# A change to a kernel

A Trainium2 kernel in raw Bass. Each change is traced through the code before it is run; then its result is given, and at the end why.

## The inputs

From the reference program:

~~~python
D_MODEL = 2048
BATCH = 1
SEQ = 256
DEPTH = 1
CTX_LEN = 256
GRID_W = 64
HEAD_DIM = 128
ATT_W = (3 * D_MODEL) // 4
N_Q_HEADS = ATT_W // HEAD_DIM
N_KV_HEADS = 4
Q_PER_KV = N_Q_HEADS // N_KV_HEADS
KV_W = N_KV_HEADS * HEAD_DIM
FNET_W = D_MODEL // 4
N_FNET_GROUPS = 4
FNET_GROUP = FNET_W // N_FNET_GROUPS
ROPE_THETA = 10000.0
ROPE_AXIS_DIM = HEAD_DIM // 2
ROPE_NFREQ = ROPE_AXIS_DIM // 2
Q_BLOCK = 128
EPS = 1e-6
OFF_Q = 0
OFF_K = OFF_Q + ATT_W
OFF_V = OFF_K + KV_W
OFF_ZA = OFF_V + KV_W
OFF_UB = OFF_ZA + ATT_W
OFF_ZB = OFF_UB + FNET_W
OFF_GA = OFF_ZB + FNET_W
OFF_GB = OFF_GA + D_MODEL
IN_W = OFF_GB + D_MODEL
R_ZA = 0
R_UB = OFF_UB - OFF_ZA
R_ZB = OFF_ZB - OFF_ZA
R_GA = OFF_GA - OFF_ZA
R_GB = OFF_GB - OFF_ZA
SB_HEADS = 16
SB_HEAD_DIM = 128
SB_BLOCK = 128
GDN_HEADS = 16
GDN_K_DIM = 128
GDN_V_DIM = 128
GDN_CONV = 4
GDN_CHUNK = 64
D_FF = -(-8 * D_MODEL // (3 * 256)) * 256
D_SB = SB_HEADS * SB_HEAD_DIM
D_GDN_K = GDN_HEADS * GDN_K_DIM
def setup_inputs(seed=0):
    out = dict(first_inputs(seed))
    for name, value in second_inputs(seed + 1).items():
        if name != "x":
            out[name + "_2"] = value
    return out
def setup_inputs(seed=0):
    import zlib
    import numpy as np
    out = dict(_drawn_inputs(seed))
    spreads = {}
    factors = {'ctx': 3.473,
     'b_ada': 8.0,
     'norm_g': 8.0,
     'q_norm_g': 8.0,
     'k_norm_g': 8.0,
     'final_g': 5.395,
     'b_mod_2': 2.756,
     'norm1_w_2': 8.0,
     'q_norm_w_2': 26.307,
     'k_norm_w_2': 28.749,
     'o_norm_w_2': 8.0,
     'norm2_w_2': 8.0}
    for name, (base, spread) in spreads.items():
        noise = np.random.default_rng([zlib.crc32(name.encode()), seed]).standard_normal(out[name].shape)
        drawn = base * np.exp(spread * noise) if base else spread * noise
        out[name] = __import__('jax').numpy.asarray(drawn.astype(out[name].dtype))
    for name, factor in factors.items():
        out[name] = (out[name] * factor).astype(out[name].dtype)
    return out
~~~

## The kernel

This version passes the check below. Parts that the changes do not touch are left out, as marked.

~~~python
from collections import deque
from contextlib import ExitStack
import numpy as np
import concourse.bass as bass
from concourse import mybir
ACT = mybir.ActivationFunctionType
ALU = mybir.AluOpType
AX = mybir.AxisListType
F32 = mybir.dt.float32
F32R = mybir.dt.float32r
BF16 = mybir.dt.bfloat16
I32 = mybir.dt.int32
EPS = 1e-6
QS = 128 ** -0.5
NR, NH, NL = 7, 5, 4
HEADS = 5
S_PLACE = (1, 7), (1, 7), (2, 7), (2, 15), (3, 7), (3, 11), (3, 15), (4, 11), (4, 15), (4, 15)
V_LATE, Z_LATE = 1, 1
R_Q, R_GATE, R_OUT, R_MIX, R_PROJ, R_FF = 1.08, 1.08, 1.05, 0.3, 1.0, 1.0
CALLS = 4
MARGIN = 0.2
AHEAD = 3
LOADS = 8
C_C, C_CC, C_C2, C_BADA, C_NG, C_FG, C_BMOD, C_N1, C_N2 = 0, 16, 32, 48, 96, 112, 128, 224, 240
C_QG, C_KG, C_QN, C_KN, C_ON, C_SEL, C_EPS, C_CONV = 256, 257, 258, 259, 260, 261, 263, 264
N_COLS = C_CONV + 192
M_SX, M_AX, M_SC, M_AC, M_GATE, M_MOD, M_A1, M_A2 = 0, 1, 2, 3, 4, 5, 11, 12
K_ID, K_ONE, K_CT, K_ST, K_DFT, K_CS = 0, 128, 256, 512, 768, 1792
N_K1 = 2048
K_TRI, K_TRII, K_MASK, K_M1, K_MNEG, K_SBM = 256, 384, 512, 896, 1024, 1280
N_K2 = 1408
class Count:
    def __init__(self, handle):
        self.handle, self.value = handle, 0
    def add(self, n, when):
        self.value += n
        return [(self, self.value, when)]
def expected(tokens):
    return max((t[2] for t in tokens), default=0.0)
class Queue:
    def __init__(self, done):
        self.ops, self.done, self.seen, self.time = [], done, {}, 0.0
    def wait(self, tokens):
        self.time = max(self.time, expected(tokens))
        for count, value, _ in tokens:
            if self.seen.get(count, 0) < value:
                self.seen[count] = value
                self.ops.append((count, value))
    def put(self, fn, needs, tell=True, cost=0.1):
        self.wait(needs)
        self.time += cost
        if not tell:
            self.ops.append(fn)
            return None
        count = self.done
        self.ops.append(lambda e: fn(e).then_inc(count.handle, 1))
        return count.add(1, self.time + 0.12)
    def mark(self):
        return [(self.done, self.done.value, self.time)]
    def play(self, e):
        for op in self.ops:
            if isinstance(op, tuple):
                e.wait_ge(op[0].handle, op[1])
            else:
                op(e)
class Store:
    def __init__(self, items, reserve=0):
        self.free = deque((x, []) for x in items)
        self.reserve = reserve
        self.leaving, self.left = [], []
    def take(self):
        while len(self.free) <= self.reserve:
            yield None
        return self.free.popleft()
    def give(self, item, tokens):
        to = self.left if any(item is x for x in self.leaving) else self.free
        to.append((item, tokens))
    def retire(self, items):
        self.leaving = items
        old, self.free = self.free, deque()
        for x in old:
            self.give(*x)
def block_kernel(nc, src, out):
    es = ExitStack()
    sem = lambda name: Count(es.enter_context(nc.semaphore(name)))
# ... lines 86 to 88 left out
    RAW = [place(f"raw{i}", [128, 1024], F32, at + 4096 * i) for i in range(NR)]
    at += 4096 * NR
    HI = [place(f"whi{i}", [128, 1024], F32R, at + 4096 * i) for i in range(NH)]
    at += 4096 * NH
    LO = [place(f"wlo{i}", [128, 1024], F32R, at + 4096 * i) for i in range(NL)]
    at += 4096 * NL
    a_h = at
    H = place("act_hi", [128, 2, 16, 256], F32R, at)
    at += 32768
    L = place("act_lo", [128, 2, 16, 256], F32R, at)
    at += 32768
    a_c = at
    XC = place("xc", [128, 16, 512], F32, a_c)
    KT = place("k_t", [128, 4, 512], F32, a_c)
    V = place("v_tok", [128, 4, 512], F32, a_c + 8192)
    PB = [place(f"prob{i}", [128, 2, 512], F32, a_c + 16384 + 4096 * i) for i in range(2)]
    PTB = [place(f"prob_t{i}", [128, 4, 256], F32, a_c + 24576 + 4096 * i) for i in range(2)]
    MH = place("m_hi", [128, 16, 256], F32R, a_c)
    ML = place("m_lo", [128, 16, 256], F32R, a_c + 16384)
    XS = place("xs", [128, 16, 256], F32, a_h + 16384)
    TX2 = [place(f"tx2_{i}", [128, 512], F32, a_c + 2048 * i) for i in range(4)]
    TX = [place(f"tx{i}", [128, 256], F32, a_c + 8192 + 1024 * i) for i in range(8)]
    MA = place("merge_a", [128, 16, 256], F32, a_c)
    OB = place("out_b", [128, 16, 256], F32, a_c + 16384)
    HR = place("h_res", [128, 16, 256], F32, a_c + 16384)
    FH = place("ff_hi", [128, 6, 256], F32R, a_c)
    FL = place("ff_lo", [128, 6, 256], F32R, a_c + 6144)
    at += 32768
    ACC = place("acc", [128, 2048], F32, at)
# ... lines 118 to 121 left out
    KB = place("kb", [128, 256], BF16, a_k + 1024 + 4 * (N_K2 - 256))
    at += 8192
    COLS = place("cols", [128, N_COLS], F32, at)
    at += 4 * N_COLS
    MOD = place("mod", [128, 16, 16], F32, at)
    at += 1024
    ONER = place("one_r", [128, 128], F32R, at + 384)
    CS = place("c_split", [128, 16, 4], F32R, at)
    CA = place("c_act", [128, 2, 16], F32, at + 256)
    TRIR = place("tri_r", [128, 128], F32R, at + 384 + 512)
    at += 384 + 1024
    BETA = place("beta", [128, 2, 16], F32, at)
    G = place("g", [128, 2, 16], F32, at + 128)
    GB = place("g_bias", [128, 3, 16], F32, at + 256)
    EA = place("ea", [128, 16], F32, at + 448)
    DTB = place("dtb", [128, 16], F32, at + 512)
    at += 576
    SM = [place(f"small{i}", [128, 8], F32, at + 32 * i) for i in range(32)]
# ... lines 140 to 143 left out
    def rounded(tile):
        return next(r for t, r in zip(T2 + TX2, T2R) if t is tile)
# ... lines 146 to 148 left out
    PS = [es.enter_context(nc.psum_tensor(f"ps{i}", [128, 512], F32)) for i in range(8)]
    spill = src["spill"]
    scratch = src["scratch"]
    PE, AC, DV, GP, SP = (Queue(sem(n)) for n in ("pe", "act", "dve", "pool", "sp"))
    raw_in = [sem(f"raw_in{i}") for i in range(NR)]
    banks = Store(PS)
# ... lines 155 to 160 left out
    ones = K1[:, K_ONE:K_ONE + 128]
    one = K1[:, K_ONE:K_ONE + 1]
    col = lambda i, n=1: COLS[:, i:i + n]
    eps = col(C_EPS)
    def k2(i, n=128):
        return K2[:, i - 256:i - 256 + n]
    def size(x):
        n = 1
        for d in x.shape[1:]:
            n *= d
        return n
    table = ["tanh"]
    def ln_table():
        if table[0] != "ln":
            table[0] = "ln"
            AC.put(lambda e: e.preload_act_table_set("natural_log_exp_and_others"), [], tell=False, cost=1.28)
    def act(o, i, func, needs, scale=1.0, bias=None, accum=None):
        kw = {"scale": scale}
        load = 0.0
        if func == ACT.Ln:
            ln_table()
        elif func == ACT.Tanh and table[0] != "tanh":
            table[0], load = "tanh", 1.28
        if bias is not None:
            kw["bias"] = bias
        if accum is not None:
            kw["accum_out"] = accum
        return AC.put(lambda e: e.activation(o, i, func, **kw), needs, cost=load + 0.08 + size(o) / 1200 + 0.09 * (not isinstance(scale, float)))
    def copy(o, i, needs, scale=1.0):
        return act(o, i, ACT.Copy, needs, scale=scale)
    def copy_v(o, i, needs):
        return DV.put(lambda e: e.tensor_copy(o, i), needs, cost=0.09 + size(o) * 0.00104)
    def tt(o, a, b, op, needs, q=None):
        return (q or DV).put(lambda e: e.tensor_tensor(o, a, b, op), needs, cost=(0.15 if q else 0.09) + size(o) * (0.0021 if q else 0.00104))
    def ts(o, a, s1, op0, needs, s2=None, op1=None, q=None):
        cost = (0.16 if q else 0.08) + size(o) * (0.0009 if q else 0.0008)
        if op1 is None:
            return (q or DV).put(lambda e: e.tensor_scalar(o, a, s1, None, op0), needs, cost=cost)
        return (q or DV).put(lambda e: e.tensor_scalar(o, a, s1, s2, op0, op1), needs, cost=cost)
    def stt(o, a, s, b, op0, op1, needs, accum=None):
        kw = {} if accum is None else {"accum_out": accum}
        return DV.put(lambda e: e.scalar_tensor_tensor(o, a, s, b, op0, op1, **kw), needs, cost=0.09 + size(o) * 0.00104)
    def mm(o, w, x, start, stop, needs=(), tell=False):
        cost = 2 * max(0.107, size(o) / 1200) if x.dtype == F32 else max(0.107, size(o) / 2400) + 0.003
        return PE.put(lambda e: e.matmul(o, w, x, start=start, stop=stop), needs, tell, cost)
    def flip(o, i, needs=(), tell=False):
        return PE.put(lambda e: e.transpose(o, i, ident), needs, tell, 0.109)
    def flip_blocks(o, i, needs):
        return DV.put(lambda e: e.transpose(o, i), needs, cost=0.09 + size(o) * 0.00104)
    def dma(o, i, count, needs=(), q=None):
        q = q or SP
        q.wait(needs)
        q.ops.append(lambda e: e.dma_start(o, i).then_inc(count.handle, 16))
        q.time += max(0.65, size(o) * 4 * 128 / 360e3)
        return count.add(16, q.time + 2.0)
    def lo_part(o, full, hi, needs):
        return tt(o, full, hi.bitcast(F32), ALU.subtract, needs)
    def split(kt, s, full, needs, scale=1.0):
        h, l = s[0](kt), s[1](kt)
        t = copy(h, full, needs, scale)
        if scale == 1.0:
            u = lo_part(l, full, h, needs + t)
        else:
            u = stt(l, full, scale, h.bitcast(F32), ALU.mult, ALU.subtract, needs + t)
        return t + u
    pair = lambda j: (lambda kt: H[:, j, kt, :], lambda kt: L[:, j, kt, :])
    U, W = pair(0), pair(1)
    def rsqrt_cols(y, v, t, needs):
        k = ts(y.bitcast(I32), v.bitcast(I32), -0.5, ALU.mult, needs, float(0x5F3759DF), ALU.add, q=GP)
        for _ in range(3):
            k = tt(t, y, y, ALU.mult, k, q=GP)
            k = tt(t, t, v, ALU.mult, k, q=GP)
            k = ts(t, t, -0.5, ALU.mult, k, 1.5, ALU.add, q=GP)
            k = tt(y, y, t, ALU.mult, k, q=GP)
        return k
    def rsqrt_apart(y, v, w, needs):
        k = act(y, v, ACT.Ln, needs)
        k = act(y, y, ACT.Exp, k, scale=-0.5)
        j = act(w, y, ACT.Square, k)
        yield j
        j = stt(w, v, -0.5, w, ALU.mult, ALU.mult, j)
        return stt(y, w, 1.5, y, ALU.add, ALU.mult, j + k)
    jobs = []
    def step():
        moved = False
        for j in list(jobs):
            if j[1] <= PE.time:
                try:
                    toks = next(j[0])
                    j[1] = expected(toks) + MARGIN if toks else PE.time
                    moved = moved or bool(toks)
                except StopIteration:
                    jobs.remove(j)
                    moved = True
        return moved
    def rest():
        if not step():
            later = [j[1] for j in jobs if j[1] > PE.time]
            if later:
                PE.time = min(later)
    def start(gen, n=0):
        for _ in range(n):
            next(gen)
        jobs.append([gen, 0.0])
    def result(gen):
        try:
            next(gen)
        except StopIteration as e:
            return e.value
    def settle():
        n = 0
        while jobs:
            rest()
            n += 1
            assert n < 9000, "jobs do not end"
    def grab_bank():
        n = 0
        while not banks.free:
            rest()
            n += 1
            assert n < 900, "no bank"
        return banks.free.popleft()
    banks.reserve = 1
# ... lines 284 to 286 left out
        def __init__(self, width, rhs, after, gate=None):
            self.width, self.rhs, self.after, self.gate = width, rhs, after, gate
            self.bank = None
    def add(item):
        stream.append(item)
    def gemm(name, weights, pieces, rhs, after, width=256, kt0=0, gate=None):
        u = Unit(width, rhs, after, gate)
        k = 0
        n = sum(pieces)
        for p in pieces:
            add({"kind": "G", "src": weights(k, p), "cols": 128 * p, "unit": u,
                 "kts": list(range(k, k + p)), "last": n - 1, "kt0": kt0})
            k += p
        return u
# ... lines 301 to 355 left out
    state = {}
    def piece(it):
        kind = it["kind"]
        if kind == "G":
            run_gemm(it)
        elif kind == "X":
            it["run"]()
        elif kind in "SBF":
            it["pe"](it)
        if kind in "GSBF":
            step()
    def ready(rhs, kt):
        n = 0
        while True:
            x = rhs(kt)
            if x[2] is not None:
                return x
            rest()
            n += 1
            assert n < 2000, "operand is never queued"
# ... lines 376 to 414 left out
    def together(units, weights, groups=((0, 4), (4, 4), (8, 4), (12, 4))):
        units = [Unit(*u) for u in units]
        out = []
        for k, n in groups:
            m = 2 if n == 4 else 3
            out.append([{"kind": "B", "src": weights(i, m, slice(128 * k, 128 * k + 128 * n)), "shape": m, "cols": 128 * m * n,
                         "pe": run_group, "units": units[i:i + m], "kts": range(k, k + n)} for i in range(0, len(units), m)])
        return out
    def run_group(it):
# ... lines 424 to 427 left out
        for u in it["units"]:
# ... lines 429 to 434 left out
            for kt in it["kts"]:
                xh, xl, needs = ready(u.rhs, kt)
                w = slice(at, at + 128)
                mm(o, hi[:, w], xl, kt == 0, False, needs + it["hi"])
                mm(o, hi[:, w], xh, False, False)
# ... lines 440 to 460 left out
    def first_loads():
        state["cols"] = dma(COLS[:, :], src["cols"], l_cols)
    def act_c():
        cols = state["cols"]
        big, _ = t1.free.popleft()
        toks = []
        for i, c in enumerate((C_C, C_CC, C_C2)):
            t = act(big[:, 16 * i:16 * i + 16], col(c, 16), ACT.Tanh, cols, scale=0.5)
            t = stt(big[:, 64 + 16 * i:80 + 16 * i], big[:, 16 * i:16 * i + 16], 1.0, col(c, 16), ALU.add, ALU.mult, t)
            f = big[:, 128 + 16 * i:144 + 16 * i]
            t = ts(f, big[:, 64 + 16 * i:80 + 16 * i], 0.5, ALU.mult, t)
            if i < 2:
                h = CS[:, :, 2 * i]
                a = copy(h, f, t)
                toks += a + lo_part(CS[:, :, 2 * i + 1], f, h, a + t)
            if i != 1:
                j = 0 if i == 0 else 1
                toks += copy(CA[:, j, :], f, t)
        state["c_act"] = toks
        t1.give(big, toks)
    GROUPS = ((0, 2), (2, 2), (4, 4), (8, 4), (12, 4))
    def s_pe(it):
        sec, j, kts = it["sec"], it["j"], it["kts"]
        c = 128 * GROUPS[j][1]
        if kts[0] == 0:
            state["rows", sec], free = grab_bank()
            PE.wait(free)
            PE.wait(state["c_act"])
        b = state["rows", sec]
        n = it["n"]
        PE.wait(it["hi"])
        last = None
        for x, w in ((0, HI[n % NH]), (1, LO[n % NL])):
            if x:
                PE.wait(it["lo"])
            for k, kt in enumerate(kts):
                last = mm(b[0:4, 0:c], CS[:, kt, :], w[:, c * k:c * k + c], kt == 0 and x == 0, kt == 15 and x == 1,
                          tell=(kt == kts[-1] and x == 1))
        pe_free[("hi", n)] = pe_free[("lo", n)] = last
        if kts[-1] == 15:
            start(s_cols(j, sec, b, last))
    def s_cols(j, sec, bank, tok):
# ... lines 503 to 507 left out
        for b in range(n):
            last = mm(bank[:, 2 * b:2 * b + 2], rows[0:4, 128 * b:128 * b + 128], COLS[0:4, C_SEL:C_SEL + 2], True, True, t,
                      tell=b == n - 1)
        t2.give(rows, last)
        toks = []
        for s in range(2):
            bias = col(C_BADA + 16 * (1 - sec) + k, n)
            i = bank[:, 0:2 * n].rearrange("p (b s) -> p s b", s=2)[:, s, :]
            slot = (M_AX, M_SX)[sec] + 2 * s
            o = MOD[:, slot, k:k + n]
            t = tt(o, i, bias, ALU.add, last)
            toks += t
            if sec == 0:
                toks += stt(o, o, 1.0, col(C_NG + k, n), ALU.add, ALU.mult, t)
        banks.give(bank, toks)
        state["mod", sec, j] = toks
        if sec == 1:
            start(h_group(j))
    def squares():
        bank, f = yield from banks.take()
        for kt in range(16):
            sq, g = yield from t2.take()
            x = XC[:, kt, :]
            if kt % 2:
                t = tt(sq[:, :], x, x, ALU.mult, state["xc"][kt // 4] + g)
            else:
                t = act(sq[:, :], x, ACT.Square, state["xc"][kt // 4] + g)
            t = mm(bank[:, :], ones, sq[:, :], kt == 0, kt == 15, t + f + state["k1"], tell=True)
            t2.give(sq, t)
        state["squares"] = bank, t
    def norm_in():
        bank, t = state["squares"]
# ... lines 540 to 550 left out
    def tiles_of(j):
        return range(GROUPS[j][0], sum(GROUPS[j]))
    def scale_x(j):
        y, r = state["r_in"]
        for kt in tiles_of(j):
            state["xr", kt] = tt(XC[:, kt, :], XC[:, kt, :], y[:, :], ALU.mult, r, q=GP)
        if j == len(GROUPS) - 1:
            t2.give(y, state["xr", 15])
# ... lines 559 to 580 left out
    def rhs_u(kt):
        return H[:, 0, kt, :], L[:, 0, kt, :], operand.get(("u", kt))
    def rhs_w(kt):
        return H[:, 1, kt, :], L[:, 1, kt, :], operand.get(("w", kt))
    def rhs_both(kt):
        return H[:, :, kt, :], L[:, :, kt, :], operand.get(("u", kt))
    kv_tok = {}
    def swap_halves(o, i, count, needs):
        dma(o[0:64, :], i[64:128, :], count, needs)
        return dma(o[64:128, :], i[0:64, :], count)
    def k_job(kv, bank, tok):
        sq, f = yield from t2.take()
# ... lines 593 to 600 left out
        bank, f = yield from banks.take()
# ... lines 602 to 630 left out
        bank, f = yield from banks.take()
# ... lines 632 to 639 left out
    def silu_job(key, bank, tok):
        w, f = yield from t1.take()
        a = act(w[:, 0:256], bank[:, 0:256], ACT.Tanh, tok + f, scale=0.5)
        a = stt(w[:, 0:256], w[:, 0:256], 1.0, bank[:, 0:256], ALU.add, ALU.mult, a)
        banks.give(bank, a)
        gate_tile[key] = w, a
    def q_job(h, bank, tok):
        kv = h // 3
        sq, f = yield from t1.take()
# ... lines 649 to 656 left out
        bank, f = yield from banks.take()
# ... lines 658 to 715 left out
        bank, f = yield from banks.take()
# ... lines 717 to 731 left out
        bank, f = yield from banks.take()
# ... lines 733 to 742 left out
        bank, f = yield from banks.take()
# ... lines 744 to 757 left out
    def tanh_job(key, bank, tok):
        w, f = yield from t1.take()
        a = act(w[:, 0:256], bank[:, 0:256], ACT.Tanh, tok + f, scale=0.5)
        banks.give(bank, a)
        gate_tile[key] = w, a
    def gated_job(key, bank, tok, done):
        while key not in gate_tile:
            yield None
        w, a = gate_tile.pop(key)
        a = stt(w[:, 0:256], w[:, 0:256], 1.0, bank[:, 0:256], ALU.add, ALU.mult, tok + a)
        banks.give(bank, a)
        done(w, a)
    def merge1_a(n):
        def done(w, a):
            gate_tile["ya", n] = w, a
        return done
    M_pair = (lambda kt: MH[:, kt, :], lambda kt: ML[:, kt, :])
    def merge1_b(n):
        def done(w, a):
            x, b = gate_tile.pop(("ya", n))
            t = tt(w[:, 0:256], w[:, 0:256], x[:, 0:256], ALU.add, a + b)
            t1.give(x, t)
            operand["m", n] = split(n, M_pair, w[:, 0:256], t + state["attn_done"], 0.5)
            t1.give(w, operand["m", n])
        return done
    def rhs_m(kt):
        return MH[:, kt, :], ML[:, kt, :], operand.get(("m", kt))
    def rhs_p(kt):
        return H[:, 1, kt, :], L[:, 1, kt, :], operand.get(("w", kt))
    def out1_job(n, bank, tok):
        x = XS[:, n, :]
        t = stt(x, bank[:, 0:256], MOD[:, M_GATE, n:n + 1], x, ALU.mult, ALU.add, tok + state["xs_in"] + state["sec", M_GATE])
        banks.give(bank, t)
        sq, f = yield from t2.take()
        a = act(sq[:, 0:256], x, ACT.Square, t + f)
        b = act(sq[:, 256:512], x, ACT.Square, t, scale=col(C_FG + n))
        if n == 0:
            state["sum"], f = yield from t2.take()
            k = copy_v(state["sum"][:, :], sq[:, :], a + b + f)
        elif n < 15:
            while ("sum", n - 1) not in state:
                yield None
            k = tt(state["sum"][:, :], state["sum"][:, :], sq[:, :], ALU.add, a + b + state["sum", n - 1])
        else:
            state["sq"], state["sum", n] = sq, a + b
            return
        state["sum", n] = k
        t2.give(sq, k)
    def boundary1():
        settle()
        for n in range(16):
            del operand["u", n]
        acc, sq = state["sum"], state["sq"]
        bank, f = grab_bank()
        mm(bank[:, :], ones, acc[:, :], True, False, state["sum", 14] + f)
        t = mm(bank[:, :], ones, sq[:, :], False, True, state["sum", 15], tell=True)
        take = lambda s: s.free.popleft()
        v, fv = take(t2)
        y, fy = take(t2)
        w, fw = take(t2)
        v2, y2, w2_ = v[:, 256:512], y[:, 256:512], w[:, 256:512]
        k = ts(v2, bank[:, 0:256], EPS / 2048, ALU.mult, t + fv, EPS * EPS, ALU.add)
        k = stt(v2, bank[:, 256:512], 1.0 / 2048, v2, ALU.mult, ALU.add, k)
        root = rsqrt_apart(y2, v2, w2_, k + fy + fw)
        next(root)
        k = ts(v[:, 0:256], bank[:, 0:256], 1.0 / 2048, ALU.mult, t, EPS, ALU.add)
        banks.give(bank, k)
        s1, s0 = state["sec", M_MOD + 1], state["sec", M_MOD]
        a1 = MOD[:, M_A1, :]
        j = stt(a1, MOD[:, M_MOD + 1, :], 1.0, col(C_N1, 16), ALU.add, ALU.mult, s1)
        j = tt(a1, a1, col(C_FG, 16), ALU.mult, j)
        t2.give(acc, t)
        t2.give(sq, t)
        r2 = result(root)
        start(u1_job(v, y, w, k, r2 + j + s0), 8)
    def u1_job(v, y, w, kv, needs):
        yield from operands(U, "u", XS, M_A1, M_MOD, y[:, 256:512], needs)
        r1 = yield from rsqrt_apart(y[:, 0:256], v[:, 0:256], w[:, 0:256], kv)
        t2.give(v, r1)
        t2.give(w, r1)
        yield from x2_job(y, r1, operand["u", 15])
    def operands(pair, name, x, a, b, r, needs):
        late = None
        for n in range(17):
            if n < 16:
                u, f = yield from t1.take()
                t = stt(u[:, :], x[:, n, :], MOD[:, a, n:n + 1], r, ALU.mult, ALU.mult, needs + f)
                h = act(pair[0](n), u[:, :], ACT.Identity, t, bias=MOD[:, b, n:n + 1])
            if late:
                n_, u_, h_ = late
                l = stt(pair[1](n_), u_[:, :], MOD[:, b, n_:n_ + 1], pair[0](n_).bitcast(F32), ALU.add, ALU.subtract, h_)
                t1.give(u_, l)
                operand[name, n_] = h_ + l
                yield None
            late = n, u, h
    def x2_job(y, r1, last):
        toks = last
        for n in range(16):
            x = XS[:, n, :]
            toks = stt(x, x, col(C_FG + n), y[:, 0:256], ALU.mult, ALU.mult, r1 + last)
            if n % 2:
                yield None
        t2.give(y, toks)
        state["spilled"] = dma(spill, XS[:, :, :], l_spill, toks)
    def m_sum(it):
        n = it["n"]
        b = []
        for c in range(2):
            bank, f = grab_bank()
            w = slice(512 * c, 512 * c + 512)
            mm(bank[:, :], ONER[:, :], HI[n % NH][:, w], True, False, f + it["hi"] + state["one_r"])
            t = mm(bank[:, :], ONER[:, :], LO[n % NL][:, w], False, True, it["lo"], tell=True)
            b.append((bank, t))
        pe_free["hi", n] = pe_free["lo", n] = t
        start(m_keep(it["slot"], 8 * it["half"], it["bias"], b))
    def m_keep(slot, at, bias, b):
        d, f = yield from t2.take()
        for c in range(2):
# ... lines 876 to 887 left out
    def m_items():
        secs = [(M_GATE, 0, C_BADA + 32, lambda kt, h: src["w_ada"][128 * kt:128 * kt + 128, 4096 + 1024 * h:5120 + 1024 * h])]
        for s in range(6):
            secs.append((M_MOD + s, 1, C_BMOD + 16 * s,
                         lambda kt, h, s=s: src["w_mod"][128 * kt:128 * kt + 128, 2048 * s + 1024 * h:2048 * s + 1024 * h + 1024]))
        for slot, vec, bias, w in secs:
            for kt in range(16):
                for half in range(2):
                    yield {"kind": "M", "src": w(kt, half), "cols": 1024, "vec": vec, "kt": kt, "half": half}
            for half in range(2):
                yield {"kind": "F", "pe": m_sum, "slot": slot, "half": half, "bias": bias}
    m_next = m_items()
    m_credit = [0.0]
    def ms(rate):
        m_credit[0] += rate
        while m_credit[0] >= 1:
            m_credit[0] -= 1
            it = next(m_next, None)
            if it:
                add(it)
    w1 = src["w1"]
    tile1 = lambda n: lambda k, p: w1[n, :, 128 * k:128 * k + 128 * p]
    def load_first():
        state["k1"] = dma(K1[:, 0:256], src["k1"][:, 0:256], l_k1)
        state["xc"] = [dma(XC[:, 4 * i:4 * i + 4, :], src["xc"][:, 4 * i:4 * i + 4, :], l_xc[i]) for i in range(4)]
        state["one_r"] = copy(ONER[:, :], ones, state["k1"])
    def load_k1():
        state["k1"] = dma(K1[:, 256:], src["k1"][:, 256:], l_k1)
# ... lines 916 to 922 left out
    def s_group(j):
        k, n = GROUPS[j]
        c, m = 128 * n, 8 // n
        return [{"kind": "S", "src": w_ada[:, kt:kt + m, off:off + c], "shape": m, "cols": 1024, "pe": s_pe, "sec": sec, "j": j,
                 "kts": range(kt, kt + m)} for sec, off in ((0, 2048 + 128 * k), (1, 128 * k)) for kt in range(0, 16, m)]
# ... lines 928 to 938 left out
    HALVES = (8, 8)
    for i in range(2):
        gemm(f"v{i}", tile1(18 + i), HALVES, rhs_both, lambda b, t, i=i: start(v_job(2 + i, b, t)), width=512)
        ms(R_Q)
    for h in range(12):
        gemm(f"q{h}", tile1(h), HALVES, rhs_u, lambda b, t, h=h: start(q_job(h, b, t)))
        ms(R_Q)
        gemm(f"za{h}", tile1(20 + h), HALVES, rhs_u, lambda b, t, h=h: start(silu_job(("za", h), b, t)))
        ms(R_Q)
    for g in range(4):
        gemm(f"ub{g}", tile1(32 + g), HALVES, rhs_u, lambda b, t, g=g: start(fourier_job(g, b, t)))
        ms(R_Q)
        gemm(f"zb{g}", tile1(36 + g), HALVES, rhs_u, lambda b, t, g=g: start(silu_job(("zb", g), b, t)))
        ms(R_Q)
    tile_p = lambda n: lambda k, p: src["w_proj"][n, :, 128 * k:128 * k + 128 * p]
    tile_pb = lambda n: lambda k, p: src["w_proj"][n, :, 128 * (12 + k):128 * (12 + k) + 128 * p]
    def gates1(n):
        gemm(f"ga{n}", tile1(40 + n), HALVES, rhs_u, lambda b, t, n=n: start(tanh_job(("ga", n), b, t)))
        ms(R_GATE)
        gemm(f"gb{n}", tile1(56 + n), HALVES, rhs_u, lambda b, t, n=n: start(tanh_job(("gb", n), b, t)))
        ms(R_GATE)
    def projs1(n):
        gemm(f"pa{n}", tile_p(n), (6, 6), rhs_p, lambda b, t, n=n: start(gated_job(("ga", n), b, t, merge1_a(n))))
        ms(R_GATE)
        gemm(f"pb{n}", tile_pb(n), (4,), rhs_p, lambda b, t, n=n: start(gated_job(("gb", n), b, t, merge1_b(n))), kt0=12)
    for n in range(2):
# ... lines 965 to 969 left out
    def reload_x():
        settle()
        v = src["xc"].rearrange("p k (s t) -> p k s t", s=2)
        needs = state["p_last"]
        state["xs_in"] = dma(XS[:, :, :], v[:, :, 0, :], l_misc, needs)
    def last_proj():
        state["p_last"] = PE.mark()
        reload_x()
    add({"kind": "X", "run": last_proj})
    tile_o = lambda w: lambda n: lambda k, p: src[w][n, :, 128 * k:128 * k + 128 * p]
    add({"kind": "X", "run": ln_table})
    for n in range(16):
        gemm(f"out{n}", tile_o("w_out")(n), HALVES, rhs_m, lambda b, t, n=n: start(out1_job(n, b, t)))
        ms(R_OUT)
    def load_k2():
        needs = state["fourier_done"] + state["attn_done"]
        t = dma(K2[:, :], src["k2"], l_k2, needs)
        dma(EA[:, :], src["a_log"].to_broadcast([128, 16]), l_k2)
        t = dma(DTB[:, :], src["dt_bias"].to_broadcast([128, 16]), l_k2)
        a = copy(KB[:, 0:128], ident, t)
        b = copy(KB[:, 128:256], k2(K_SBM), t)
        b = copy(TRIR[:, :], k2(K_TRI), t)
        c = act(EA[:, :], EA[:, :], ACT.Exp, t)
        state["k2"] = t + b + c
    def more_tiles():
        free = PE.mark()
        for x in TX:
            t1.give(x, free)
        for x in TX2:
            t2.give(x, free)
    def sb_q(h, bank, tok):
        sq, f = yield from t1.take()
        s = act(sq[:, :], bank[:, 0:256], ACT.Square, tok + f)
        yield s
        b2, f = yield from banks.take()
        t = mm(b2[:, 0:256], ones, sq[:, :], True, True, s + f, tell=True)
        v = ts(sq[:, :], b2[:, 0:256], 1.0 / 128, ALU.mult, t, EPS, ALU.add)
        banks.give(b2, v)
        y, f = yield from t1.take()
        w, f2 = yield from t1.take()
        r = yield from rsqrt_apart(y[:, :], sq[:, :], w[:, :], v + f + f2)
        t1.give(sq, r)
        q = stt(w[:, :], bank[:, 0:256], col(C_QN), y[:, :], ALU.mult, ALU.mult, r)
        banks.give(bank, q)
        t1.give(y, q)
        gate_tile["qn", h] = w, q
    def sb_k(h, bank, tok):
        sq, f = yield from t1.take()
        kg, f2 = yield from t1.take()
        s = act(sq[:, :], bank[:, 0:256], ACT.Square, tok + f)
        c = copy(kg[:, :], bank[:, 0:256], f2, scale=col(C_KN))
        banks.give(bank, c)
        yield s
# ... lines 1023 to 1026 left out
        sm, f = yield from small.take()
        k = ts(sm[:, 0:2], b2[:, 0:2], 1.0 / 128, ALU.mult, t + f, EPS, ALU.add)
        banks.give(b2, k)
        t1.give(sq, t)
        r = rsqrt_cols(sm[:, 2:4], sm[:, 0:2], sm[:, 4:6], k)
        r = ts(sm[:, 2:4], sm[:, 2:4], QS, ALU.mult, r, q=GP)
        gate_tile["kg", h] = kg, c
        gate_tile["rk", h] = sm, r
    def sb_v(h, bank, tok):
        vt, f = yield from t1.take()
        c = copy(vt[:, :], bank[:, 0:256], tok + f)
        banks.give(bank, c)
        yield c
        b2, f = yield from banks.take()
        PE.wait(f + c)
        flip(b2[:, 0:128], vt[:, 0:128])
        t = flip(b2[:, 128:256], vt[:, 128:256], tell=True)
        c = copy(vt[:, :], b2[:, 0:256], t)
        banks.give(b2, c)
        gate_tile["vt", h] = vt, c
# ... lines 1047 to 1052 left out
        bank, f = yield from banks.take()
# ... lines 1054 to 1082 left out
        bank, f = yield from banks.take()
# ... lines 1084 to 1094 left out
        bank, f = yield from banks.take()
# ... lines 1096 to 1107 left out
        bank, f = grab_bank()
# ... lines 1109 to 1123 left out
        bank, f = yield from banks.take()
# ... lines 1125 to 1146 left out
        bank, f = yield from banks.take()
# ... lines 1148 to 1187 left out
                gate_tile["sq", h] = th, a
# ... lines 1189 to 1195 left out
    def both(x):
        return x.rearrange("p (a t) -> p a t", a=2)
    def two(x):
        return x.unsqueeze(1).to_broadcast([128, 2, x.shape[1]])
# ... lines 1200 to 1239 left out
    def gdn_main(h):
# ... lines 1241 to 1254 left out
        while ("sq", h) not in gate_tile or ("kq", 1, h) not in state:
            yield None
        kq, _ = state.pop(("kq", h))
        sq, tq = gate_tile.pop(("sq", h))
# ... lines 1259 to 1293 left out
        bank, f = yield from banks.take()
# ... lines 1295 to 1307 left out
        bank, f = yield from banks.take()
# ... lines 1309 to 1316 left out
        bank, f = yield from banks.take()
# ... lines 1318 to 1321 left out
        bank, f = yield from banks.take()
# ... lines 1323 to 1326 left out
        bank, f = yield from banks.take()
# ... lines 1328 to 1333 left out
        bank, f = yield from banks.take()
# ... lines 1335 to 1341 left out
        for i in range(2):
            a = act(u[:, 128 * i:128 * i + 128], bank[:, 128 * i:128 * i + 128], ACT.Square, t + k + c, accum=so[:, i:i + 1])
        f2c, vc, wc, yc = s2[:, 2:4], s2[:, 4:6], s2[:, 6:8], s1[:, 2:4]
        k = tt(f2c, fq, fq, ALU.mult, a + tr, q=GP)
        k = tt(vc, f2c, so, ALU.mult, k, q=GP)
        k = ts(vc, vc, 1.0 / 128, ALU.mult, k, EPS, ALU.add, q=GP)
        k = rsqrt_cols(yc, vc, wc, k)
        k = tt(yc, yc, fq, ALU.mult, k, q=GP)
        yield k
        for i in range(2):
            c = copy(u[:, 128 * i:128 * i + 128], bank[:, 128 * i:128 * i + 128], k + a, scale=yc[:, i:i + 1])
        banks.give(bank, c)
        small.give(s1, c)
        small.give(s2, c)
        while ("z", h) not in gate_tile:
            yield None
        z, tz = gate_tile.pop(("z", h))
        yield c + tz
        bank, f = yield from banks.take()
        PE.wait(f + c)
        flip(bank[:, 0:128], u[:, 0:128])
        t = flip(bank[:, 128:256], u[:, 128:256], tell=True)
        t1.give(u, t)
        k = stt(OB[:, h, :], bank[:, 0:256], MOD[:, 13, 0:1], z[:, :], ALU.mult, ALU.mult, t + tz + state["on"])
        banks.give(bank, k)
        t1.give(z, k)
        state["ob", h] = k
    def ob_job():
        for h in range(16):
            while ("ob", h) not in state:
                yield None
            operand["ob", h] = split(h, W, OB[:, h, :], state["ob", h] + state["pa_done"])
            yield operand["ob", h]
    def pa_job(n, bank, tok):
        while ("ga2", n) not in gate_tile:
            yield None
# ... lines 1378 to 1387 left out
    def pb_job(n, bank, tok):
        while ("gb2", n) not in gate_tile:
            yield None
        w, a = gate_tile.pop(("gb2", n))
        a = stt(w[:, :], w[:, :], 1.0, bank[:, 0:256], ALU.add, ALU.mult, tok + a)
        banks.give(bank, a)
        a = tt(MA[:, n, :], MA[:, n, :], w[:, :], ALU.add, a + state["ma", n])
        t1.give(w, a)
        while "u_done" not in state:
            yield None
        operand["m2", n] = split(n, U, MA[:, n, :], a + state["u_done"], 0.5)
    def rhs_oa(kt):
        return H[:, 1, kt, :], L[:, 1, kt, :], operand.get(("oa", kt))
    def rhs_ob(kt):
        return H[:, 1, kt, :], L[:, 1, kt, :], operand.get(("ob", kt))
    def rhs_m2(kt):
        return H[:, 0, kt, :], L[:, 0, kt, :], operand.get(("m2", kt))
    def rhs_u2(kt):
        return H[:, 1, kt, :], L[:, 1, kt, :], operand.get(("u2", kt))
    def reload_h():
        n = 0
        while ("ob", 15) not in operand:
            rest()
            n += 1
            assert n < 2000, "operand is never made"
        needs = [t for h in range(16) for t in operand["ob", h]]
        state["h_in"] = dma(HR[:, :, :], spill, l_spill, needs + state["spilled"])
    def out2_job(n, bank, tok):
        x = HR[:, n, :]
        t = stt(x, bank[:, 0:256], MOD[:, M_MOD + 2, n:n + 1], x, ALU.mult, ALU.add, tok + state["h_in"] + state["sec", M_MOD + 2])
        banks.give(bank, t)
        sq, f = yield from t1.take()
        a = act(sq[:, :], x, ACT.Square, t + f)
        if n == 0:
            state["sum2"], f = yield from t1.take()
# ... lines 1423 to 1429 left out
            return
        state["sum2", n] = k
        t1.give(sq, k)
    def boundary2():
        settle()
        acc, sq = state["sum2"], state["sq2"]
        bank, f = grab_bank()
        mm(bank[:, 0:256], ones, acc[:, :], True, False, state["sum2", 14] + f)
        t = mm(bank[:, 0:256], ones, sq[:, :], False, True, state["sum2", 15], tell=True)
        t1.give(sq, t)
        y, fy = t1.free.popleft()
        w, fw = t1.free.popleft()
        k = ts(acc[:, :], bank[:, 0:256], 1.0 / 2048, ALU.mult, t, EPS, ALU.add)
        banks.give(bank, k)
        root = rsqrt_apart(y[:, :], acc[:, :], w[:, :], k + fy + fw)
        next(root)
        k = stt(MOD[:, M_A2, :], MOD[:, M_MOD + 4, :], 1.0, col(C_N2, 16), ALU.add, ALU.mult, state["sec", M_MOD + 4])
        r = result(root)
        t1.give(acc, r)
        t1.give(w, r)
        start(u2_job(y, r + k + state["sec", M_MOD + 3]), 8)
    def u2_job(y, needs):
        yield from operands(W, "u2", HR, M_A2, M_MOD + 3, y[:, :], needs)
        t1.give(y, operand["u2", 15])
    ff_hi = lambda kt: H[:, 0, kt, :] if kt < 16 else FH[:, kt - 16, :]
    ff_lo = lambda kt: L[:, 0, kt, :] if kt < 16 else FL[:, kt - 16, :]
    def up_job(half, i, bank, tok):
        while ("wg", half, i) not in gate_tile:
            yield None
        w, a = gate_tile.pop(("wg", half, i))
        a = tt(w[:, :], w[:, :], bank[:, 0:256], ALU.mult, tok + a)
        banks.give(bank, a)
        operand["ff", half, i] = split(i, (ff_hi, ff_lo), w[:, :], a + state.get("down", []), 0.5)
        t1.give(w, operand["ff", half, i])
    def down_job(half, n, bank, tok):
        x = HR[:, n, :]
        g = MOD[:, M_MOD + 5, n:n + 1]
        if half == 0:
            k = stt(x, bank[:, 0:256], g, x, ALU.mult, ALU.add, tok + state["sec", M_MOD + 5])
            banks.give(bank, k)
            state["down", n] = k
# ... lines 1471 to 1475 left out
        banks.give(bank, k)
        cnt, fc = yield from swaps.take()
        d = dma(out[128 * n:128 * n + 128, :], o[:, :], cnt, k + fc)
        swaps.give(cnt, d)
        t1.give(o, d)
        state.setdefault("stored", []).extend(d)
    l_gc = sem("l_gc")
    w2 = src["w2"]
    tile2 = lambda n: lambda k, p: w2[n, :, 128 * k:128 * k + 128 * p]
    def enter2():
        load_k2()
        more_tiles()
        state["on"] = ts(MOD[:, 13, 0:1], col(C_ON), 0.5, ALU.mult, [])
    add({"kind": "X", "run": boundary1})
    add({"kind": "X", "run": enter2})
    def gate_a(n):
        gemm(f"ga{n}", tile2(112 + n), HALVES, rhs_u, lambda b, t, n=n: start(tanh_job(("ga2", n), b, t)))
        ms(R_PROJ)
    def proj_a(n):
        def after(b, t, n=n):
            start(pa_job(n, b, t))
            if n == 15:
                state["pa_done"] = t
                start(ob_job())
        gemm(f"pa{n}", tile_o("p_a")(n), HALVES, rhs_oa, after)
        ms(R_PROJ)
    def stick(h, x):
        def after(b, t, h=h, x=x):
            start((sb_q, sb_k, sb_v)[x](h, b, t))
            if x == 2:
                start(sb_main(h))
        if h == 0 and x < 2:
            return 256, rhs_u, after
        if h < 16:
            gemm(f"{'qkv'[x]}a{h}", tile2(16 * x + h), HALVES, rhs_u, after)
            ms(R_MIX)
    def delta(h, x):
        if not 0 <= h < 16:
            return
        if x == 3:
            gemm(f"zb{h}", tile2(96 + h), HALVES, rhs_u, lambda b, t, h=h: start(silu_job(("z", h), b, t)))
            ms(R_MIX)
            return
        def after(b, t, h=h, x=x):
            start(conv_job(h, x, b, t))
            if x == 0:
                start(gdn_main(h))
        if h == 0 and x < 2:
            return 256, rhs_u, after
        gemm(f"{'qkv'[x]}b{h}", tile2(48 + 16 * x + h), HALVES, rhs_u, after,
             gate=(lambda h=h: h < HEADS or ("ob", h - HEADS) in state) if x == 0 else None)
        ms(R_MIX)
    first = together([stick(0, 0), stick(0, 1), delta(0, 0), delta(0, 1)],
                     lambda i, m, w: w2[24 * i:24 * i + 17:16, :, w].rearrange("u p c -> p u c"))
    for j in range(4):
        stream.extend(first[j])
    add({"kind": "B", "src": src["w_ba"], "cols": 512, "pe": ba_pe})
    for h in range(16 + max(V_LATE, Z_LATE)):
        if h > 0:
# ... lines 1535 to 1541 left out
    def retire_tiles():
        t1.retire(TX)
        t2.retire(TX2)
    add({"kind": "X", "run": retire_tiles})
    LEAD = 5
# ... lines 1547 to 1552 left out
    def gate_b(n):
        def after(b, t, n=n):
            start(tanh_job(("gb2", n), b, t))
            if n == 15:
                state["u_done"] = t
        gemm(f"gb{n}", tile2(128 + n), HALVES, rhs_u, after)
        ms(R_PROJ)
    def proj_b(n):
        gemm(f"pb{n}", tile_o("p_b")(n), HALVES, rhs_ob, lambda b, t, n=n: start(pb_job(n, b, t)))
        ms(R_PROJ)
    LEAD = 6
# ... lines 1564 to 1578 left out
    def feed(half, i, x):
        def after(b, t):
            start((up_job if x else lambda half, i, b, t: silu_job(("wg", half, i), b, t))(half, i, b, t))
        if half == 0 and i < 2:
            return 256, rhs_u2, after
        gemm(f"w{'gu'[x]}{half}_{i}", tile_o(("w_gate", "w_up")[x])(22 * half + i), HALVES, rhs_u2, after)
        ms(R_FF)
# ... lines 1586 to 1602 left out
        def _(e):
            PE.play(e)
        @block.scalar
        def _(e):
            AC.play(e)
        @block.vector
        def _(e):
            DV.play(e)
        @block.gpsimd
        def _(e):
            GP.play(e)
        @block.sync
        def _(e):
            SP.play(e)
    es.close()
def _constants():
    f = np.float32
    k1 = np.zeros((128, N_K1), f)
    k1[:, K_ID:K_ID + 128] = np.eye(128)
    k1[:, K_ONE:K_ONE + 128] = 1
    inv = 10000.0 ** (-np.arange(32) / 32)
    pos = np.stack([np.repeat(np.arange(4.0), 64), np.tile(np.arange(64.0), 4)])
    ang = (pos[:, None, :] * inv[None, :, None]).reshape(64, 256)
    k1[:, K_CT:K_CT + 256] = np.concatenate([np.cos(ang), np.cos(ang)])
    k1[:, K_ST:K_ST + 256] = np.concatenate([-np.sin(ang), np.sin(ang)])
    a = 2 * np.pi * (np.outer(np.arange(256), np.arange(256)) % 256) / 256
    for i in range(2):
        k1[:, K_DFT + 512 * i:K_DFT + 512 * i + 256] = np.cos(a)[128 * i:128 * i + 128]
        k1[:, K_DFT + 512 * i + 256:K_DFT + 512 * i + 512] = -np.sin(a)[128 * i:128 * i + 128]
    b = 2 * np.pi * (np.outer(np.arange(128), np.arange(128)) % 128) / 128
    s = 0.5 / np.sqrt(256 * 128)
    k1[:, K_CS:K_CS + 128] = np.cos(b) * s
    k1[:, K_CS + 128:K_CS + 256] = np.sin(b) * s
    k2 = np.zeros((128, N_K2 - 256), f)
    i, j = np.meshgrid(np.arange(128), np.arange(128), indexing="ij")
    put = lambda at, x: k2.__setitem__((slice(None), slice(at - 256, at - 256 + x.shape[1])), x)
    put(K_TRI, i > j)
    put(K_TRII, i <= j)
    for n, s in enumerate((2, 4, 8, 16, 32, 64)):
        put(K_MASK + 64 * n, ((i // s % 2 == 0) & (j // s == i // s + 1))[:, np.arange(128) // s % 2 == 1])
    put(K_M1, (i % 2 == 1) & (j == i - 1))
    put(K_MNEG, np.concatenate([np.where(i > j, f(-1e30), f(0)), np.zeros((128, 128), f)], 1))
    put(K_SBM, np.where(i >= j, f(-1e30), f(0)))
    return k1, k2
def _lay_out(x):
# ... lines 1648 to 1669 left out
    d["xc"] = np.ascontiguousarray(np.concatenate([fm(x["x"]), fm(x["ctx"])], 2))
    cols = np.zeros((128, N_COLS), np.float32)
    def put(at, a):
        cols[:, at:at + a.shape[1]] = a
    for at, n in ((C_C, "c"), (C_CC, "c_ctx"), (C_C2, "c_2"), (C_BADA, "b_ada"), (C_NG, "norm_g"), (C_FG, "final_g"),
                  (C_BMOD, "b_mod_2"), (C_N1, "norm1_w_2"), (C_N2, "norm2_w_2"), (C_QN, "q_norm_w_2"), (C_KN, "k_norm_w_2"),
                  (C_ON, "o_norm_w_2")):
        put(at, vec(x[n].reshape(-1)))
    put(C_QG, x["q_norm_g"].reshape(128, 1)[perm])
    put(C_KG, x["k_norm_g"].reshape(128, 1)[perm])
    put(C_CONV, x["conv_w_2"][0].reshape(4, 48, 128).transpose(2, 1, 0).reshape(128, 192))
    cols[0:4, C_SEL:C_SEL + 2] = [[1, 0], [1, 0], [0, 1], [0, 1]]
    cols[:, C_EPS] = EPS
    d["cols"] = cols
    d["k1"], d["k2"] = _constants()
    return d
def kernel(**inputs):
    import concourse.bacc as bacc
    from concourse.bass_utils import run_bass_kernel_spmd
    x = {k: np.asarray(v) for k, v in inputs.items()}
    arrays = _lay_out(x)
    nc = bacc.Bacc("TRN2", target_bir_lowering=False, num_devices=1)
    src = {k: nc.dram_tensor("in_" + k, v.shape, F32, kind="ExternalInput").ap() for k, v in arrays.items()}
    src["spill"] = nc.dram_tensor("spill", (128, 16, 256), F32).ap()
    src["scratch"] = nc.dram_tensor("scratch", (16, 256), F32).ap()
    out = nc.dram_tensor("out_0_dram", (2048, 256), F32, kind="ExternalOutput").ap()
# ... lines 1696 to 1699 left out
~~~

## The check

Each version is built for the chip and then run in the instruction-level simulator with its race detector on. The run must end, and the outputs must be finite and agree with the reference within bounds. A version can fail by a data race, a semaphore race, a deadlock, NaN or inf, wrong values, a read of memory that it has not written, or a refusal by the build. The simulator fills memory that was never written with NaN and refuses most reads of bytes that still belong to an earlier tile. The race detector takes semaphore waits and drains, with what follows from them, as order. Queue order serves between TensorE's matmuls and transposes, except in the row-tile case below; on another engine it does not order a compute instruction's write after an earlier compute instruction's read, whatever the distance. It also counts as data races, when nothing orders them, two engines on one PSUM bank and 32-partition quadrant, reads included; two matmuls from different row tiles of one tiling mode into one bank and quadrant; and two Pool instructions in which different Q7 cores both read or both write the same 16 partitions, the cores being counted from each operand's start partition. A wait on an engine's compute instruction covers its earlier compute instructions. Most reads of SBUF or PSUM bytes last written under another tensor's name are refused, padding included.

## Change 1, to the kernel above

~~~diff
--- before.py
+++ after.py
@@ -16,15 +16,15 @@
 HEADS = 5
 S_PLACE = (1, 7), (1, 7), (2, 7), (2, 15), (3, 7), (3, 11), (3, 15), (4, 11), (4, 15), (4, 15)
 V_LATE, Z_LATE = 1, 1
-R_Q, R_GATE, R_OUT, R_MIX, R_PROJ, R_FF = 1.08, 1.08, 1.05, 0.3, 1.0, 1.0
+R_Q, R_GATE, R_OUT, R_MIX, R_PROJ, R_FF = 1.08, 1.08, 1.0, 0.3, 1.0, 1.0
 CALLS = 4
 MARGIN = 0.2
 AHEAD = 3
 LOADS = 8
 C_C, C_CC, C_C2, C_BADA, C_NG, C_FG, C_BMOD, C_N1, C_N2 = 0, 16, 32, 48, 96, 112, 128, 224, 240
-C_QG, C_KG, C_QN, C_KN, C_ON, C_SEL, C_EPS, C_CONV = 256, 257, 258, 259, 260, 261, 263, 264
+C_QG, C_KG, C_QN, C_KN, C_ON, C_SEL, C_EPS, C_E2, C_CONV = 256, 257, 258, 259, 260, 261, 263, 264, 272
 N_COLS = C_CONV + 192
-M_SX, M_AX, M_SC, M_AC, M_GATE, M_MOD, M_A1, M_A2 = 0, 1, 2, 3, 4, 5, 11, 12
+M_SX, M_AX, M_SC, M_AC, M_GATE, M_MOD, M_A1, M_A2, M_ON, M_FG = 0, 1, 2, 3, 4, 5, 11, 12, 13, 14
 K_ID, K_ONE, K_CT, K_ST, K_DFT, K_CS = 0, 128, 256, 512, 768, 1792
 N_K1 = 2048
 K_TRI, K_TRII, K_MASK, K_M1, K_MNEG, K_SBM = 256, 384, 512, 896, 1024, 1280
@@ -234,7 +234,8 @@
             k = tt(y, y, t, ALU.mult, k, q=GP)
         return k
     def rsqrt_apart(y, v, w, needs):
-        k = act(y, v, ACT.Ln, needs)
+        return rsqrt_from(y, v, w, act(y, v, ACT.Ln, needs))
+    def rsqrt_from(y, v, w, k):
         k = act(y, y, ACT.Exp, k, scale=-0.5)
         j = act(w, y, ACT.Square, k)
         yield j
@@ -477,6 +478,8 @@
                 j = 0 if i == 0 else 1
                 toks += copy(CA[:, j, :], f, t)
         state["c_act"] = toks
+        t = tt(MOD[:, M_FG, :], col(C_FG, 16), col(C_FG, 16), ALU.mult, cols)
+        ts(MOD[:, M_FG, :], MOD[:, M_FG, :], EPS, ALU.add, t)
         t1.give(big, toks)
     GROUPS = ((0, 2), (2, 2), (4, 4), (8, 4), (12, 4))
     def s_pe(it):
@@ -790,7 +793,7 @@
         banks.give(bank, t)
         sq, f = yield from t2.take()
         a = act(sq[:, 0:256], x, ACT.Square, t + f)
-        b = act(sq[:, 256:512], x, ACT.Square, t, scale=col(C_FG + n))
+        b = copy(sq[:, 256:512], sq[:, 0:256], a, scale=MOD[:, M_FG, n:n + 1])
         if n == 0:
             state["sum"], f = yield from t2.take()
             k = copy_v(state["sum"][:, :], sq[:, :], a + b + f)
@@ -809,18 +812,20 @@
             del operand["u", n]
         acc, sq = state["sum"], state["sq"]
         bank, f = grab_bank()
-        mm(bank[:, :], ones, acc[:, :], True, False, state["sum", 14] + f)
-        t = mm(bank[:, :], ones, sq[:, :], False, True, state["sum", 15], tell=True)
         take = lambda s: s.free.popleft()
         v, fv = take(t2)
         y, fy = take(t2)
         w, fw = take(t2)
-        v2, y2, w2_ = v[:, 256:512], y[:, 256:512], w[:, 256:512]
-        k = ts(v2, bank[:, 0:256], EPS / 2048, ALU.mult, t + fv, EPS * EPS, ALU.add)
-        k = stt(v2, bank[:, 256:512], 1.0 / 2048, v2, ALU.mult, ALU.add, k)
-        root = rsqrt_apart(y2, v2, w2_, k + fy + fw)
+        m1, m2 = (slice(256 * i, 256 * i + 256) for i in range(2))
+        mm(bank[:, m2], ones, acc[:, m2], True, False, state["sum", 14] + f)
+        t2_ = mm(bank[:, m2], ones, sq[:, m2], False, True, state["sum", 15], tell=True)
+        mm(bank[:, m1], ones, acc[:, m1], True, False)
+        t = mm(bank[:, m1], ones, sq[:, m1], False, True, tell=True)
+        k = act(y[:, m2], bank[:, m2], ACT.Ln, t2_ + fy, scale=1.0 / 2048, bias=col(C_E2))
+        j = ts(v[:, m2], bank[:, m2], 1.0 / 2048, ALU.mult, t2_ + fv, EPS * EPS, ALU.add)
+        root = rsqrt_from(y[:, m2], v[:, m2], w[:, m2], k + j + fw)
         next(root)
-        k = ts(v[:, 0:256], bank[:, 0:256], 1.0 / 2048, ALU.mult, t, EPS, ALU.add)
+        k = ts(v[:, m1], bank[:, m1], 1.0 / 2048, ALU.mult, t, EPS, ALU.add)
         banks.give(bank, k)
         s1, s0 = state["sec", M_MOD + 1], state["sec", M_MOD]
         a1 = MOD[:, M_A1, :]
@@ -980,7 +985,8 @@
     add({"kind": "X", "run": ln_table})
     for n in range(16):
         gemm(f"out{n}", tile_o("w_out")(n), HALVES, rhs_m, lambda b, t, n=n: start(out1_job(n, b, t)))
-        ms(R_OUT)
+        if n < 14:
+            ms(R_OUT)
     def load_k2():
         needs = state["fourier_done"] + state["attn_done"]
         t = dma(K2[:, :], src["k2"], l_k2, needs)
@@ -1362,7 +1368,7 @@
         flip(bank[:, 0:128], u[:, 0:128])
         t = flip(bank[:, 128:256], u[:, 128:256], tell=True)
         t1.give(u, t)
-        k = stt(OB[:, h, :], bank[:, 0:256], MOD[:, 13, 0:1], z[:, :], ALU.mult, ALU.mult, t + tz + state["on"])
+        k = stt(OB[:, h, :], bank[:, 0:256], MOD[:, M_ON, 0:1], z[:, :], ALU.mult, ALU.mult, t + tz + state["on"])
         banks.give(bank, k)
         t1.give(z, k)
         state["ob", h] = k
@@ -1439,9 +1445,10 @@
         t1.give(sq, t)
         y, fy = t1.free.popleft()
         w, fw = t1.free.popleft()
+        j = act(y[:, :], bank[:, 0:256], ACT.Ln, t + fy, scale=1.0 / 2048, bias=eps)
         k = ts(acc[:, :], bank[:, 0:256], 1.0 / 2048, ALU.mult, t, EPS, ALU.add)
-        banks.give(bank, k)
-        root = rsqrt_apart(y[:, :], acc[:, :], w[:, :], k + fy + fw)
+        banks.give(bank, j + k)
+        root = rsqrt_from(y[:, :], acc[:, :], w[:, :], j + k + fw)
         next(root)
         k = stt(MOD[:, M_A2, :], MOD[:, M_MOD + 4, :], 1.0, col(C_N2, 16), ALU.add, ALU.mult, state["sec", M_MOD + 4])
         r = result(root)
@@ -1485,7 +1492,7 @@
     def enter2():
         load_k2()
         more_tiles()
-        state["on"] = ts(MOD[:, 13, 0:1], col(C_ON), 0.5, ALU.mult, [])
+        state["on"] = ts(MOD[:, M_ON, 0:1], col(C_ON), 0.5, ALU.mult, [])
     add({"kind": "X", "run": boundary1})
     add({"kind": "X", "run": enter2})
     def gate_a(n):
@@ -1679,7 +1686,7 @@
     put(C_KG, x["k_norm_g"].reshape(128, 1)[perm])
     put(C_CONV, x["conv_w_2"][0].reshape(4, 48, 128).transpose(2, 1, 0).reshape(128, 192))
     cols[0:4, C_SEL:C_SEL + 2] = [[1, 0], [1, 0], [0, 1], [0, 1]]
-    cols[:, C_EPS] = EPS
+    cols[:, C_EPS], cols[:, C_E2] = EPS, EPS * EPS
     d["cols"] = cols
     d["k1"], d["k2"] = _constants()
     return d
~~~

### Trace

1. Hunks in order.
- `R_OUT` goes from 1.05 to 1.0: pacing of `m_next` items.
- `C_E2` = 264 is new, `C_CONV` goes from 264 to 272, so `N_COLS` goes from 456 to 464; `M_ON` = 13 and `M_FG` = 14 name slots of `MOD`.
- `rsqrt_apart` is split; `rsqrt_from` starts after the Ln.
- `act_c` gains two VectorE ops that write `MOD[:, M_FG, :]`.
- `out1_job`: `b` becomes a Copy of `sq[:, 0:256]` scaled by `MOD[:, M_FG, n:n + 1]`.
- `boundary1`: four half-bank matmuls on one PSUM bank; an Ln on ScalarE and a `ts` on VectorE read `bank[:, m2]`.
- The out loop calls `ms(R_OUT)` only for n < 14.
- `gdn_main` and `enter2`: 13 is renamed `M_ON`.
- `boundary2`: an Ln on ScalarE reads `bank[:, 0:256]` beside the existing `ts`.
- `_lay_out` fills column `C_E2`.

2. Layout. `COLS` grows by 32 bytes per partition and everything placed after it moves by 32, a multiple of 4. The growth is small and the total cannot be formed, since several `place` lines are left out. `MOD` is `[128, 16, 16]`, so slot 14 is in range. Slots 5 to 10 are `M_MOD + s`, then 11, 12 and 13, so 14 is free in the printed code. `put(C_CONV, ...)` writes columns 272 to 463, ending at `N_COLS`. `col(C_E2)` arrives with the `COLS` DMA. The readers of `C_CONV` are in `conv_job`, which is left out.

3. `rsqrt_apart`. It is now a plain function that queues the Ln at once and returns the generator. The printed callers use `yield from rsqrt_apart(...)`, which evaluates the call at the point where the old body began. The order of queued instructions is the same.

4. `M_FG` writer and reader. The `tt` waits on `cols`, and the `ts` waits on the `tt` token `t`. The token of the `ts` is dropped. Does the Copy in `out1_job` read the slot unordered? It needs `a`, and `a` needs `t` from the `stt` on VectorE, queued long after `act_c`. A wait on an engine's compute instruction covers its earlier compute instructions, so the ScalarE wait for that `stt` covers the `ts`. The Copy also waits on `a`, which orders its read of `sq[:, 0:256]`. A `[128, 1]` fp32 scale on a Copy is already used in `sb_k` with `col(C_KN)`, and the Trainium skill page "ScalarE: Activation LUTs" allows per-partition pointer scales.

5. Values. Old: v2 = EPS/2048·Σx² + EPS² + Σ(g·x)²/2048. New: the second half holds x²·(g² + EPS), so Σ/2048 + EPS² gives the same sum. The Ln with `scale=1.0 / 2048` and bias EPS² takes the same argument as `v[:, m2]`.

6. Accumulation in `boundary1`. The order is m2 start, m2 stop, m1 start, m1 stop. The third matmul's `start=True` clears the written-bits of the whole bank, but the m2 group is complete by then and its data stays. The fourth adds onto the m1 columns that the third set. The sums come out right. The third and fourth need `state["sum", 14]` and `state["sum", 15]`, which the TensorE queue already waited for.

7. Readers of the bank in `boundary1`. Let the TensorE count after the second matmul be p, so `t2_` is (pe, p) and `t` is (pe, p+1). ScalarE gets `act(y[:, m2], bank[:, m2], ACT.Ln, t2_ + fy, ...)`: it waits for pe ≥ p and for the release tokens of `y`. VectorE gets `ts(v[:, m2], bank[:, m2], ..., t2_ + fv, ...)`: it waits for pe ≥ p and for the release tokens of `v`. Does any wait order these two? `j` does not contain `k`, and `k` does not contain `j`. `fy` and `fv` come from earlier `give` calls, so they name instructions queued before both. The first join is `k + j + fw` at the Exp, after both reads. Both read columns 256 to 511 of one `[128, 512]` fp32 tensor, which is one 2 KiB bank, on all four quadrants. The check counts two engines on one bank and quadrant as a data race, reads included.

8. The same readers against TensorE. `mm(bank[:, m1], ones, acc[:, m1], True, False)` and the matmul that gives `t` have empty `needs`, so they follow the second matmul directly. The Ln and the first `ts` wait only for p, not p+1. TensorE writes columns 0 to 255 while two other engines may read columns 256 to 511 of that bank. The Trainium skill page "PSUM — Partial Sum Buffer" states that different columns of one bank and quadrant still collide, and that a ScalarE read with a VectorE read collides too. The old code had one token `t` after the last matmul and only VectorE readers. The later `ts(v[:, m1], bank[:, m1], ..., t, ...)` also has no wait on the Ln, and `banks.give(bank, k)` hands on only the VectorE token.

9. Could a left-out line add the order? `boundary1`, `act`, `ts`, `mm` and `Queue.put` are printed in full, and `put` waits only on `needs`. The missing order holds on every schedule.

10. `boundary2`. `j = act(..., bank[:, 0:256], ACT.Ln, t + fy, ...)` and `k = ts(acc, bank[:, 0:256], ..., t, ...)` both wait on `t` and not on each other. This is the same ScalarE and VectorE conflict, met later in the run.

11. Pacing. `m_items` yields 7 × 34 = 238 items. The out loop gave 16 × 1.05 = 16.8 credits and now gives 14, so about 3 items move later. `boundary1` reads `state["sec", M_MOD + 1]`, which needs the first 102 items. The printed calls give (2 + 24 + 8) × 1.08 = 36.72; `gates1` and `projs1` give 3 × 1.08 per n, or 51.84 if all 16 run; with 14 the sum is 102.56. The loops at lines 928 to 938 and 965 to 969 and the setter in `m_keep` are left out, so the count is not certain. The printed part reaches 102 with little margin, and the author's cut at 14 fits that count.

12. Weighing. Steps 2 to 6 close. Step 11 leaves a small chance of a build-time failure on a missing key, which the printed count does not show. The certain fault is in `boundary1`: ScalarE, VectorE and TensorE touch one PSUM bank with no wait between them, and `boundary2` repeats it. The forecast is a data race on the PSUM bank in `boundary1`.

Verdict before the run: it fails with a data race (chance of passing: 3 in 100).

### Result

The version failed with a data race.

~~~text
PsumBankConflict: PSUM bank conflict (core 0): DVE READ(ps0) and the earlier PE WRITE(ps0) both use PSUM bank 0, partitions 0-31, and nothing orders them: the earlier instruction is PE instruction #5624 and engine DVE is only synchronized with PE instructions through #5622.
Prior Instruction I-6466 :  PE Matmult out=[dt.float32@ps0_set:[[512, 128], [1, 256]]] in=[dt.float32@t2_2_143_set:[[512, 128], [1, 256]], dt.float32@k1_95_set+128:[[2048, 128], [1, 128]]] start_tensor_calc=False stop_tensor_calc=True tile_size=(128, 128) tile_position=(0, 0)  update:S[pe]++1
Current Instruction I-31143 : DVE TensorScalarPtr wait:S[pe]>=433 out=[dt.float32@t2_1_142_set+256:[[512, 128], [1, 256]]] in=[dt.float32@ps0_set+256:[[512, 128], [1, 256]], 0.00048828125, 0.000000000001] op0=AluOpType.mult reverse0=False op1=AluOpType.add reverse1=False apply_transpose=False is_tensor_scalar_addr=False is_scalar_tensor_tensor=False is_tensor_tensor_scan=False negate_second_output=False  update:S[dve]++1
~~~

## Trying a fix

Steps 7 and 8 found this. PE instruction #5624 is the fourth `mm`, on columns 0 to 255 of `ps0`; the DVE read at `+256` is `j = ts(v[:, m2], ...)`, whose wait `S[pe]>=433` is `t2_`, reaching only #5622. Step 10's `boundary2` pair needs order too.

~~~diff
--- before.py
+++ after.py
@@ -818,10 +818,12 @@
         w, fw = take(t2)
         m1, m2 = (slice(256 * i, 256 * i + 256) for i in range(2))
-        mm(bank[:, m2], ones, acc[:, m2], True, False, state["sum", 14] + f)
-        t2_ = mm(bank[:, m2], ones, sq[:, m2], False, True, state["sum", 15], tell=True)
-        mm(bank[:, m1], ones, acc[:, m1], True, False)
+        b2, f2 = grab_bank()
+        mm(b2[:, m2], ones, acc[:, m2], True, False, state["sum", 14] + f2)
+        t2_ = mm(b2[:, m2], ones, sq[:, m2], False, True, state["sum", 15], tell=True)
+        mm(bank[:, m1], ones, acc[:, m1], True, False, f)
         t = mm(bank[:, m1], ones, sq[:, m1], False, True, tell=True)
-        k = act(y[:, m2], bank[:, m2], ACT.Ln, t2_ + fy, scale=1.0 / 2048, bias=col(C_E2))
-        j = ts(v[:, m2], bank[:, m2], 1.0 / 2048, ALU.mult, t2_ + fv, EPS * EPS, ALU.add)
+        k = act(y[:, m2], b2[:, m2], ACT.Ln, t2_ + fy, scale=1.0 / 2048, bias=col(C_E2))
+        j = ts(v[:, m2], b2[:, m2], 1.0 / 2048, ALU.mult, t2_ + k + fv, EPS * EPS, ALU.add)
+        banks.give(b2, k + j)
         root = rsqrt_from(y[:, m2], v[:, m2], w[:, m2], k + j + fw)
         next(root)
@@ -1447,5 +1449,5 @@
         w, fw = t1.free.popleft()
         j = act(y[:, :], bank[:, 0:256], ACT.Ln, t + fy, scale=1.0 / 2048, bias=eps)
-        k = ts(acc[:, :], bank[:, 0:256], 1.0 / 2048, ALU.mult, t, EPS, ALU.add)
+        k = ts(acc[:, :], bank[:, 0:256], 1.0 / 2048, ALU.mult, t + j, EPS, ALU.add)
         banks.give(bank, j + k)
         root = rsqrt_from(y[:, :], acc[:, :], w[:, :], j + k + fw)
~~~

The m2 sums now have their own bank, finished before `t2_`; the m1 matmuls touch the other. In both boundaries the VectorE read waits for the Ln, and each release covers its readers. The new risk is a second bank in `boundary1`, but `settle` has ended all jobs by then, so most of the eight should be free. A fault later in the run, in left-out lines or in the `MOD` slot 14, stays possible but unlikely. Chance of passing: 88 in 100.

The patched version passed the check.

The run confirms that two banks and the ordered readers satisfy the check; the patched version was not run on a chip. It cures the fault. The early `m2` group and both early Ln calls stay; given up are a second bank in `boundary1` and the overlap of each Ln with its `ts`. The run tested both boundaries together, so the `boundary2` hunk is not proven alone.

## Why change 1 failed

The rule stands in the check and in the Trainium skill page "PSUM — Partial Sum Buffer": two engines on one bank and quadrant collide even on disjoint columns. That page reports status 1004 and wrong data for the reader, so a chip would be harmed where the accesses overlap (not run). Before the change, both matmuls covered `bank[:, :]` and the readers, VectorE alone, waited on the last.

The trace in hindsight. Step 8 decided it, with p = 433. Step 12 overstates `boundary2`: both readers there wait on the last matmul `t`, so only the ScalarE and VectorE pair repeats, not the TensorE one. Step 7's ScalarE and VectorE pair was not the one reported; the patched version orders it, and it orders step 10's pair in `boundary2` too. Step 11 rested on left-out loops and assumed 16 trips of `gates1` and `projs1`; its 102.56 recounts as 36.72 + 51.84 + 14. The build got through `boundary1` with no missing key, which settles that doubt and the space doubt of step 2.

To carry over. When one matmul group is split into column halves of a PSUM bank so that a reader can start early, check that waits order each reader against every TensorE write to the same bank and quadrant, the reader after the write or the write after the reader, or that the halves sit in different banks. When a second engine is added as a reader of the same bank and quadrant, check that waits order one reader after the other.
